# A change to a kernel

A Trainium2 kernel in raw Bass. Each change is traced through the code before it is run; then its result is given, and at the end why.

## The inputs

From the reference program:

~~~python
D_MODEL = 1024
BATCH = 1
SEQ = 512
DEPTH = 1
D_MIX = D_MODEL
HEAD_DIM = 64
RWKV_WIDTH = D_MIX // 2
SB_WIDTH = D_MIX - RWKV_WIDTH
RWKV_HEADS = RWKV_WIDTH // HEAD_DIM
SB_HEADS = SB_WIDTH // HEAD_DIM
DECAY_LORA = 64
ICLR_LORA = 64
SHIFT_COLS = 3 * RWKV_WIDTH + DECAY_LORA + ICLR_LORA
RWKV_COLS = SHIFT_COLS + RWKV_WIDTH
SB_COLS = 4 * SB_WIDTH
IN_COLS = RWKV_COLS + SB_COLS
Q_BLOCK = 128
NORM_EPS = 1e-6
GN_EPS = 64e-5
N_MIXERS = 4
CHUNK = 64
CONV_K = 5
PLE_DIM = 256
GDN_QK_HEADS = 8
GDN_V_HEADS = 16
GDN_HEAD_DIM = 128
GDN_KEY_WIDTH = GDN_QK_HEADS * GDN_HEAD_DIM
GDN_VAL_WIDTH = GDN_V_HEADS * GDN_HEAD_DIM
GDN_CONV_CH = 2 * GDN_KEY_WIDTH + GDN_VAL_WIDTH
GDN_IN = GDN_CONV_CH + GDN_VAL_WIDTH + 4 * GDN_V_HEADS
M2_D_INNER = 2 * D_MODEL
M2_HEAD_DIM = 64
M2_HEADS = M2_D_INNER // M2_HEAD_DIM
M2_GROUPS = 4
M2_HEADS_PER_GROUP = M2_HEADS // M2_GROUPS
M2_STATE = 128
M2_CONV_CH = M2_D_INNER + 2 * M2_GROUPS * M2_STATE
HG_EXPAND = 128
GLA_HEADS = 4
def setup_inputs(seed=0):
    out = dict(first_inputs(seed))
    for name, value in second_inputs(seed + 1).items():
        if name != "x":
            out[name + "_2"] = value
    return out
def setup_inputs(seed=0):
    import zlib
    import numpy as np
    out = dict(_drawn_inputs(seed))
    spreads = {}
    factors = {'decay_w2': 3.48,
     'k_k': 6.434,
     'k_a': 4.229,
     'rwkv_ln_w': 4.797,
     'rwkv_ln_b': 7.968,
     'sb_norm_g': 4.571,
     'gdn_norm_w_2': 5.218,
     'moe_b_group_2': 140.477,
     'moe_b_router_2': 18.805}
    for name, (base, spread) in spreads.items():
        noise = np.random.default_rng([zlib.crc32(name.encode()), seed]).standard_normal(out[name].shape)
        drawn = base * np.exp(spread * noise) if base else spread * noise
        out[name] = jnp.asarray(drawn.astype(out[name].dtype))
    for name, factor in factors.items():
        out[name] = (out[name] * factor).astype(out[name].dtype)
    return out
~~~

## The kernel

This version passes the check below. Parts that the changes do not touch are left out, as marked.

~~~python
from contextlib import ExitStack
import math
import numpy as np
import concourse.bass as bass
from concourse import mybir
F32 = mybir.dt.float32
BF16 = mybir.dt.bfloat16
U8 = mybir.dt.uint8
U32 = mybir.dt.uint32
I32 = mybir.dt.int32
ALU = mybir.AluOpType
ACT = mybir.ActivationFunctionType
X_AXIS = mybir.AxisListType.X
P = 128
SEQ, D = 512, 1024
NT = SEQ // P
ND = D // P
HD = 64
# ... lines 19 to 29 left out
NEXP, NGRP, EPG, HID = 32, 4, 8, 256
PLE = 256
LEVELS = 7
# ... lines 33 to 38 left out
        self.per = self.names.get("per iteration")
        self.owed = 0
    def step(self, name=None):
        self.k += 1
        if name is not None:
            self.names[name] = self.k
        n, self.owed = 1 + self.owed, 0
        return self.sem, self.unit * n
# ... lines 47 to 57 left out
    def at(self, name, i=None):
        if "steps" in self.names or "per iteration" in self.names:
            return self.sem, self.value(self.names[name], i)
        return self.sem, self.value(self.names.get(name, 1), i)
# ... lines 62 to 77 left out
def repeat(ap, n):
    return ap.unsqueeze(1).to_broadcast([ap.shape[0], n, ap.shape[1]])
def build(nc, a, out, book):
# ... lines 81 to 88 left out
    hT = sb("hT", [P, ND, SEQ])
    yT = sb("yT", [P, 2 * ND, SEQ])
    W = sb("W", [P, 2, 6 * D])
    ident = sb("ident", [P, P])
    ones = sb("ones", [P, P])
# ... lines 94 to 96 left out
    LT = sb("LT", [P, P])
# ... lines 98 to 109 left out
    ps = ctx.enter_context(nc.psum_tensor("ps", [P, 8, 512], F32))
    FIXED, FSLOTS = 4, P // 2
# ... lines 112 to 116 left out
    MAXIT = (MAXT + 1) // 2
    NTAB = 2 * MAXIT + 2
    NOROW = 4096
# ... lines 120 to 122 left out
    def take(*shape):
        n = math.prod(shape)
        ap = arena[:, cut[0]:cut[0] + n]
        cut[0] += n
        assert cut[0] <= arena.shape[1], cut[0]
        if len(shape) == 2:
            return ap.rearrange("p (a b) -> p a b", a=shape[0])
        if len(shape) == 3:
            return ap.rearrange("p (a b c) -> p a b c", a=shape[0], b=shape[1])
        if len(shape) == 4:
            return ap.rearrange("p (a b c d) -> p a b c d", a=shape[0], b=shape[1], c=shape[2])
        return ap
# ... lines 135 to 139 left out
    def rows(name):
# ... lines 141 to 181 left out
    def _(act):
        act.preload_act_table_set("natural_log_exp_and_others")
        act.dma_start(crow[0:ND, :], rows("c")).then_inc(c_in, 16)
        for name, at, n in PARAMS:
# ... lines 186 to 206 left out
        for k in range(ND):
            act.wait_ge(*su_pe.at(f"x^T {k}"))
            act.activation(hT[:, k, :], ps[:, (k + 2) % 8, :], ACT.Identity, scale=gs[:, k:k + 1],
                           bias=modc[:, k:k + 1]).then_inc(*su_act.step(f"h {k}"))
        su_act.close()
    @runs("gpsimd")
    def _(pool):
        def link(ins, name=None):
            ins.then_inc(*su_pool.step(name))
            pool.wait_ge(*su_pool.last())
# ... lines 217 to 238 left out
        for lv in range(LEVELS - 1):
            half = 1 << lv
# ... lines 241 to 304 left out
        def link(ins, name=None):
            ins.then_inc(*su_dve.step(name))
            dve.wait_ge(*su_dve.last())
# ... lines 308 to 329 left out
        link(dve.scalar_tensor_tensor(out=gs, in0=modc[:, 8:16], scalar=1.0, in1=par[:, PAR_G:PAR_G + 8],
                                      op0=ALU.add, op1=ALU.mult), "scales")
# ... lines 332 to 407 left out
        t, h, mm = bank // 2, bank % 2, None
# ... lines 409 to 420 left out
        for j, c0 in enumerate(wq_cols):
# ... lines 422 to 459 left out
    def _(pe):
# ... lines 461 to 495 left out
        def body(n, last):
# ... lines 497 to 522 left out
            def remainders(h):
                pe.wait_ge(*rw_dve.at(f"sb sp {h}", n))
                for j in range(NT):
                    o = OFF[j]
                    pe.matmul(ZP[h][:, o:o + WID[j]], NGE2[:], spl[h][:, o:o + WID[j]], start=False, stop=(j == NT - 1),
                              skip_group_check=True)
# ... lines 529 to 532 left out
                pe.matmul(ZP[h][:, OFF[1] + 2 * P:OFF[1] + 3 * P], NON[:], wt[:, h, 2 * P:3 * P], start=False, stop=True,
                          skip_group_check=True)
                pe.matmul(ZP[h][:, OFF[0] + 2 * P:OFF[0] + 4 * P], NON[:], wt[:, h, 0:2 * P], start=False, stop=True,
                          skip_group_check=True).then_inc(*rw_pe.step(f"sb R {h}"))
# ... lines 537 to 609 left out
            for lv in range(1, LEVELS):
                top, joined = lv == LEVELS - 1, lv == LEVELS - 2
# ... lines 612 to 676 left out
            for c in range(NT):
# ... lines 678 to 704 left out
                for part in range(2):
                    for h in range(2):
                        r = slice(h * HD, h * HD + HD)
                        of = tok[:, c, 2, r] if part else U[:, r]
                        mm = pe.matmul(ps[r, 7, cs], of, Q[:, h, c, 2 * part + 1, :], start=(c == 0 and part == 0), stop=(part == 1),
                                       skip_group_check=True)
# ... lines 711 to 731 left out
        def link(ins, name=None):
            ins.then_inc(*S.step(name))
            act.wait_ge(*S.last())
        after(act, SETUP[:2])
        S = lo_act
# ... lines 737 to 752 left out
        S = rw_act
# ... lines 754 to 861 left out
        def link(ins, name=None):
            ins.then_inc(*S.step(name))
            pool.wait_ge(*S.last())
        after(pool, SETUP)
        S = lo_pool
# ... lines 867 to 879 left out
        S = rw_pool
# ... lines 881 to 898 left out
    def _(dve):
        def link(ins, name=None):
            ins.then_inc(*S.step(name))
            dve.wait_ge(*S.last())
# ... lines 903 to 905 left out
        S = lo_dve
# ... lines 907 to 909 left out
        link(dve.scalar_tensor_tensor(out=lora, in0=lora, scalar=mu, in1=loraraw[:, 1:SEQ + 1], op0=ALU.mult, op1=ALU.add))
# ... lines 911 to 921 left out
        S = rw_dve
        rw_dve.credit(dve)
        def body(n, last):
# ... lines 925 to 992 left out
            def turned(lv):
                for h in range(2):
                    dve.wait_ge(*rw_dve.at(f"T {h} {lv - 1}", n))
                    if lv == LEVELS - 2:
                        dve.transpose(Tc[:, h, :, :].rearrange("p c t -> p (c t)"), TTc[:, h, :, :].rearrange("p c t -> p (c t)"))\
                           .then_inc(*rw_dve.step(f"turned {h} {lv}"))
                        continue
                    for to, of, g in ((slice(0, P), slice(0, P), 0), (HALF[0], HALF[1], 1), (HALF[1], HALF[0], 1)):
                        dve.transpose(Tc[to, h, 2 * g:2 * g + 2, :].rearrange("p c t -> p (c t)"),
                                      TTc[of, h, 2 * g:2 * g + 2, :].rearrange("p c t -> p (c t)")).then_inc(*rw_dve.step(f"turned {h} {lv}"))
# ... lines 1003 to 1098 left out
    def _(act):
        def keep_xT(t):
            act.wait_ge(*o1_pe.at(f"x^T {t}"))
            act.activation(hT[:, :, t * P:(t + 1) * P], ps[:, 2 * t:2 * t + 2, :].rearrange("p b (k c) -> p (b k) c", k=4), ACT.Copy)\
               .then_inc(*o1_act.step(f"hT {t}"))
# ... lines 1104 to 1121 left out
        def link(ins, name=None):
            ins.then_inc(*o1_dve.step(name))
            dve.wait_ge(*o1_dve.last())
# ... lines 1125 to 1187 left out
    gate_rows = nc.dram_tensor("gate_rows", (HD, SEQ), F32, kind="Internal").ap()
# ... lines 1189 to 1192 left out
    first = Stage(steps("first_head_products"), steps("first_head_vector"), steps("first_head_scalar"))
# ... lines 1194 to 1213 left out
    def _(sp):
        sp.wait_ge(*o1_pe.at("y 3 1"))
        qkv_cols = ((0, 0, P), (P, D, P), (2 * P, 2 * D, 2 * P))
        for dst, c0, each in qkv_cols:
# ... lines 1218 to 1226 left out
        for d in range(2):
            rows = gate_rows.flatten().rearrange("(a n) -> a n", a=1)[:, 48 * d * SEQ:(48 * d + 2) * SEQ]
            sp.dma_start(XD[:, 2 * d:2 * d + 2, :].rearrange("p b t -> p (b t)"), rows.to_broadcast([P, 2 * SEQ])).then_inc(gr_in.sem, 16)
        sp.wait_ge(*first.pe.at("projected"))
        for dst, c0, each in qkv_cols:
# ... lines 1232 to 1234 left out
        def gate_sums_in(n):
            for d in range(2):
                at = slice((48 * d + 2 * n) * SEQ, (48 * d + 2 * n + 2) * SEQ) if isinstance(n, int) else bass.ds(n * 2 * SEQ + 48 * SEQ * d, 2 * SEQ)
                rows = gate_rows.flatten().rearrange("(a n) -> a n", a=1)[:, at]
# ... lines 1239 to 1257 left out
    def _(pe):
# ... lines 1259 to 1261 left out
        def gate_sums():
# ... lines 1263 to 1271 left out
            mm.then_inc(*ab_pe.step("rows"))
            ab_pe.close()
        def project(s, j, half):
            k0 = PLACE[j]
            if half == 0:
# ... lines 1277 to 1281 left out
                if k0 < 2 and s.ago:
                    pe.wait_ge(*s.ago.act.at("v tokens", s.ago.i))
# ... lines 1284 to 1289 left out
        def z_part(s, t, ks=range(ND)):
            if t == 0 and ks[0] == 0:
                pe.wait_ge(*(gz_in.at("in", s.ago.i) if s.ago else (gz0_in, 16)))
                pe.wait_ge(*s.act.at("norm ln 0", s.i))
                pe.wait_ge(*s.act.at("norm ln 1", s.i))
            for k in ks:
                mm = pe.matmul(ps[:, 4 if t < 2 else 1, 256 * (t % 2):256 * (t % 2) + 256], hT[:, k, t * P:(t + 1) * P],
                               wz[:, k, :], start=(k == 0), stop=(k == ND - 1))
            if t % 2 and ks[-1] == ND - 1:
                mm.then_inc(*s.pe.step("z half" if t == 1 else "z"))
# ... lines 1300 to 1310 left out
        def solved(s, st):
            cc = blocks(st)
            if st == 0:
                pe.wait_ge(*s.ago.dve.at(f"T 1 {LEVELS - 1}", s.ago.i))
                pe.wait_ge(*s.ago.act.at("v tokens", s.ago.i))
                pe.wait_ge(*s.ago.act.at("k tokens", s.ago.i))
# ... lines 1317 to 1341 left out
        def norm(s, j):
# ... lines 1343 to 1345 left out
            if not s.ago:
                pe.wait_ge(*ab_act.at("rows"))
            pe.matmul(ps[:, 3 + PLACE[j], :], ones[:], ctmp[j], start=True, stop=True).then_inc(*s.pe.step(f"norm {j}"))
# ... lines 1349 to 1361 left out
        def v_tokens(s):
# ... lines 1363 to 1369 left out
            mm.then_inc(*s.pe.step("v tokens"))
        def k_tokens(s):
# ... lines 1372 to 1375 left out
            mm.then_inc(*s.pe.step("k tokens"))
# ... lines 1377 to 1387 left out
        def levels(s, scan):
            for lv in range(1, LEVELS):
                top, joined = lv == LEVELS - 1, lv == LEVELS - 2
                for st in range(3):
                    if st < 2:
# ... lines 1393 to 1411 left out
                        if top:
                            pe.wait_ge(*s.act.at(("k tokens", "v tokens")[g], s.i))
                            pe.nop().then_inc(admitted, 1)
                            for m in (0, 2, 1, 3, 4, 6, 5, 7):
                                q = HALF[m % 4 // 2]
                                mm = pe.matmul(small((4, 7)[g], m)[q, :], TTgc[q, g, m, :], ident[q, q], start=True, stop=True)
                            mm.then_inc(*s.pe.step(f"Tt {g} {lv}"))
                    if st == 0 and lv == 1:
                        z_part(s, 2, range(3))
                    if st == 0 and joined:
                        z_part(s, 3, range(2))
                    if st == 1 and top:
# ... lines 1424 to 1431 stand in the diff
                        if not top:
                            pe.wait_ge(*s.dve.at(f"turned {g} {lv}", s.i))
                        pe.nop().then_inc(admitted, 1)
                        for m in (0, 2, 1, 3, 4, 6, 5, 7):
                            if joined:
# ... lines 1437 to 1535 left out
    def _(act):
        def link(ins, S, name=None):
            ins.then_inc(*S.step(name))
            act.wait_ge(*S.last())
        after(act, OUT1)
        S = ab_act
# ... lines 1542 to 1551 left out
        def gate_sums():
            act.wait_ge(*ab_pe.at("rows"))
            for d in range(2):
                r = slice(32 * d, 32 * d + 32)
                act.activation(gcT[r, :], ps[r, 2 + d, :], ACT.Copy).then_inc(*S.step("rows"))
# ... lines 1557 to 1577 left out
        def decay(s, c):
# ... lines 1579 to 1582 left out
            for b in range(4):
                act.activation(at[:, b, :], at[:, b, :], ACT.Abs, bias=pcg[:, 0, c, b:b + 1]).then_inc(*s.act.step(f"abs {c}"))
# ... lines 1585 to 1631 left out
        def keep_y(s, e, ago):
            if ago and s.i == 0:
                return s.act.skip(f"ago y {e}")
            kind = "ago " if ago else ""
            act.wait_ge(*s.pe.at(f"{kind}o^T {e}", s.i))
            k = 2 * ((LOOPS if s.i is None else s.i) - (1 if ago else 0)) + e
            act.activation(yT[:, k, :], ps[:, 3 + e, :], ACT.Copy, scale=nw[:, 0:1]).then_inc(*s.act.step(f"{kind}y {e}"))
# ... lines 1639 to 1750 left out
    def _(dve):
        def link(ins, S, name=None):
            ins.then_inc(*S.step(name))
            dve.wait_ge(*S.last())
        after(dve, OUT1)
        S = ab_dve
# ... lines 1757 to 1779 left out
            link(dve.tensor_tensor(pre[:, 5, :, :], pre[:, 6, :, :], pre[:, 3, :, :], ALU.subtract), S, "sums")
# ... lines 1781 to 1794 left out
            link(dve.tensor_scalar(pcg[:, 0:3, :, :].rearrange("p q t (d e) -> p (q t d) e", d=2), src, 1.0, None, ALU.mult), s.dve, "columns")
# ... lines 1796 to 1896 left out
        def attention(s, c, of):
            dve.wait_ge(*of.act.at(f"D {c}", of.i))
            dve.wait_ge(*of.dve.at("qk masked", of.i))
            for d in range(2):
                dve.tensor_tensor(attnT[:, c, 2 * d:2 * d + 2, :], XD[:, 2 * d:2 * d + 2, c * P:c * P + P],
                                  repeat(qkm[:, c, d, :], 2), ALU.mult).then_inc(*s.dve.step(f"attention {c}"))
# ... lines 1903 to 1906 left out
        def put_blocks(s, g, lv):
# ... lines 1908 to 1910 left out
            if lv < LEVELS - 2:
                dve.wait_ge(*s.dve.at(f"T {g} {lv}", s.i))
                dve.transpose(Tgc[:, g, :, :].rearrange("p m t -> p (m t)"), TTgc[:, g, :, :].rearrange("p m t -> p (m t)"))\
                   .then_inc(*s.dve.step(f"turned {g} {lv + 1}"))
        k_, q_, v0, v1 = ORDER
        def first_level(s, g):
# ... lines 1917 to 1920 left out
            for q in HALF:
                dve.copy_predicated(Tgc[q, g, :, :].rearrange("p (c b) t -> p c b t", c=2), first_block[q, :, :].unsqueeze(1).to_broadcast([HD, 2, 4, HD]),
                                    Nn[q, 2 * g:2 * g + 2, :, q]).then_inc(*s.dve.step(f"turned {g} 1"))
            dve.wait_ge(*s.dve.at(f"turned {g} 1", s.i))
# ... lines 1925 to 2037 left out
    lng, lnb = take(2, D), take(2, D)
    stats = take(NT, 2, 6)
    mv = take(NT, 2)
# ... lines 2041 to 2047 stand in the diff
    e8, e8b, eq8, oh1, oh2 = [take(NT, EPG) for _ in range(5)]
    gmax, gsum4, v1, v2, dd, wa, wb = [take(NT) for _ in range(7)]
    pick = take(2, NT, NEXP)
    both = take(NT, NEXP)
    cnt, starts, held_by, key, pos, big, code = [take(NEXP) for _ in range(7)]
# ... lines 2053 to 2056 left out
    nf = take(1)
# ... lines 2058 to 2060 left out
    pkf, rkf = take(2 * NT, FIXED), take(2 * NT)
# ... lines 2062 to 2068 left out
    xg = yTall[:, 0:2 * D].rearrange("p (b d) -> p b d", b=2)
    xgT = yTall[:, 2 * D:4 * D].rearrange("p (b k t) -> p b k t", b=2, k=ND)
    yrow = yTall[:, 4 * D:6 * D].rearrange("p (b d) -> p b d", b=2)
    Ak = yTall[:, 6 * D:7 * D].rearrange("p (j r) -> p j r", j=2 * NT)
    Bk = yTall[:, 7 * D:7 * D + 2 * NT * NTAB].rearrange("p (j n) -> p j n", j=2 * NT)
# ... lines 2074 to 2076 left out
    idxu = sb("idxu", [P, NTAB], U32)
    idxf = sb("idxf", [P, 2], U32)
    etab = sb("etab", [1, 2 * NTAB], I32)
    nit = sb("nit", [1, 1], I32)
# ... lines 2081 to 2086 left out
    o2_pe, o2_dve, o2_act, o2_pool = steps("out2_products"), steps("out2_vector"), steps("out2_scalar"), steps("out2_pool")
    o2_in = [sem(f"out2_weights_in{s}") for s in range(3)]
    ln_in, rt_in, x2_out, p_in = sem("layernorm_in"), sem("router_in"), sem("x2_rows_out"), sem("p_in")
    KW = ND * HID
    NL = NGRP + NEXP
# ... lines 2092 to 2098 left out
    def weights(b, j, lane, of=piece):
# ... lines 2100 to 2106 left out
    def layernorm(dve, act_steps, S, t, which, name, eps, halves, parts=1):
        def link(ins, n=None):
            ins.then_inc(*S.step(n))
            dve.wait_ge(*S.last())
# ... lines 2111 to 2116 left out
        link(dve.scalar_tensor_tensor(out=xtok[:, t, :], in0=xtok[:, t, :], scalar=mv[:, t, 0:1], in1=lng[:, which, :],
                                      op0=ALU.subtract, op1=ALU.mult))
        dve.wait_ge(*act_steps.at(f"{name} rstd {t}"))
        for i in range(parts):
            cols = slice(D // parts * i, D // parts * (i + 1))
            dve.scalar_tensor_tensor(out=xtok[:, t, cols], in0=xtok[:, t, cols], scalar=lrs[:, t:t + 1], in1=lnb[:, which, cols],
                                     op0=ALU.mult, op1=ALU.add).then_inc(*S.step(f"{name} {t}" if i == parts - 1 else f"{name} {t} half"))
# ... lines 2124 to 2130 left out
    def _(sp):
# ... lines 2132 to 2134 left out
        def keep_rows(t):
            sp.wait_ge(*o2_dve.at(f"x2 {t}"))
# ... lines 2137 to 2139 left out
        for c in range(4):
# ... lines 2141 to 2145 left out
            if c == 3:
                sp.wait_ge(*o2_pe.at("y 0"))
            sp.dma_start(ring[c % 3], w_out2[:, 4 * c:4 * c + 4, :]).then_inc(o2_in[c % 3], 16)
        for w in range(2):
            for dst, name in ((lng, "ln_g_2"), (lnb, "ln_b_2")):
                sp.dma_start(dst[:, w, :], flat(name)[:, w * D:(w + 1) * D].to_broadcast([P, D])).then_inc(ln_in, 16)
# ... lines 2152 to 2158 stand in the diff
        fixed_load(1, 1)
        sp.wait_ge(*o2_pe.at("y 2"))
        fixed_load(1, 2)
        for t in range(NT - 1):
            keep_rows(t)
        sp.wait_ge(*o2_pe.at(f"h {NT - 1}"))
        fixed_load(1, 0)
        keep_rows(NT - 1)
        sp.wait_ge(*o2_pe.at("logits"))
        fixed_load(0, 0)
        sp.dma_start(ptok, a["p_2"][0, 0].rearrange("(t p) c -> p t c", p=P)).then_inc(p_in, 16)
    @runs("tensor")
    def _(pe):
        def turn_x2(t):
# ... lines 2173 to 2187 stand in the diff
            for t in range(NT):
                if c == 3 and t == NT - 1:
                    turn_x2(0)
                for h in range(2):
# ... lines 2192 to 2196 left out
                                       stop=(c == 3 and k == 3))
                    if c == 3:
                        mm.then_inc(*o2_pe.step(f"h {t}" if h else f"half {t}"))
            if c < 3:
# ... lines 2201 to 2217 stand in the diff
        pe.matmul(ps[:, 7, 0:NT * NEXP], LT[:], both.rearrange("p t e -> p (t e)"), start=False, stop=True, skip_group_check=True)\
          .then_inc(*o2_pe.step("ranks"))
        for k in range(2):
            pe.wait_ge(*o2_dve.at(f"fixed rows {k}"))
            for j in range(NT * k, NT * k + NT):
                mm = pe.matmul(ps[0:FSLOTS, 6, 0:FIXED], rows_a[:, j, :], rows_b[:, j, :], start=(j == 0), stop=(j == 2 * NT - 1))
        mm.then_inc(*o2_pe.step("fixed indices"))
        pe.wait_ge(*o2_dve.at("compared"))
        pe.matmul(ps[:, 5, 0:NEXP], ones[0:NEXP, :], cmpd[0:NEXP, :], start=True, stop=True).then_inc(*o2_pe.step("order"))
        pe.wait_ge(*o2_dve.at("table ends"))
        for lane in range(2):
            mm = pe.matmul(ps[0:1, 4, NTAB * lane:NTAB * lane + NTAB], etf[:, lane:lane + 1], ident[:, 0:NTAB], start=True, stop=True)
        mm.then_inc(*o2_pe.step("table"))
# ... lines 2231 to 2236 stand in the diff
        after(act, GDN)
        rsqrt_of(act, o2_dve, o2_act, 0, "x2")
        rsqrt_of(act, o2_dve, o2_act, 1, "x2")
        keep_xT(0)
        rsqrt_of(act, o2_dve, o2_act, 2, "x2")
        keep_xT(1)
        keep_xT(2)
# ... lines 2244 to 2256 stand in the diff
        act.activation(dd, dd, ACT.Exp).then_inc(*o2_act.step("exp experts"))
        o2_act.close()
    @runs("gpsimd")
    def _(pool):
        after(pool, GDN)
        for j in range(EPG):
            pool.memset(desc[:, j:j + 1], float(EPG - j)).then_inc(*o2_pool.step())
        pool.iota(iota, [[1, P]], base=0, channel_multiplier=0, allow_small_or_imprecise_dtypes=True).then_inc(*o2_pool.step())
        for at, base, step in ((64, 0, 24), (0, 8, 24), (32, 16, 24), (96, 96, 8)):
            pool.iota(slot_rank[:, at:at + 32].rearrange("p (e j) -> p e j", j=4), [[1, 8], [step, 4]], base=base, channel_multiplier=0,
                      allow_small_or_imprecise_dtypes=True).then_inc(*o2_pool.step())
        for at, base in ((0, 0), (32, 8)):
            pool.iota(slot_fixed[:, at:at + 32].rearrange("p (e j) -> p e j", j=4), [[1, 8], [16, 4]], base=base, channel_multiplier=0,
                      allow_small_or_imprecise_dtypes=True).then_inc(*o2_pool.step())
        pool.iota(tok8, [[P, 2 * NT]], base=-NOROW, channel_multiplier=1, allow_small_or_imprecise_dtypes=True).then_inc(*o2_pool.step())
# ... lines 2272 to 2274 left out
        pool.memset(held_by[:, 0:FIXED], float(FSLOTS)).then_inc(*o2_pool.step("constants"))
        pool.wait_ge(*o2_pe.at(f"h {NT - 1}"))
        pool.memset(xg, 0.0).then_inc(*o2_pool.step("token rows zeroed"))
        o2_pool.close()
    ex = {e: steps(f"experts_{n}") for e, n in (("pe", "products"), ("dve", "vector"), ("act", "scalar"), ("pool", "pool"))}
    ex0 = {e: steps(f"fixed_tiles_{n}") for e, n in (("pe", "products"), ("dve", "vector"), ("act", "scalar"), ("pool", "pool"))}
    ex_w = [[steps(f"experts_{n}_in{b}", 16) for b in range(2)] for n in KINDS]
    ex_g = [sem(f"experts_tokens_in{b}") for b in range(2)]
    ex_y = [sem(f"experts_rows_out{b}") for b in range(2)]
    fixed_g = [sem(f"fixed_tokens_in{b}") for b in range(2)]
# ... lines 2285 to 2288 left out
        S = of_tile("dve", i)
# ... lines 2290 to 2294 left out
        S = of_tile("dve", i)
# ... lines 2296 to 2300 left out
    def keep_y(dve, b, i):
        S = of_tile("dve", i)
        dve.wait_ge(*of_tile("pe", i).at(f"down {b}", i))
        if i is not None:
            dve.wait_ge(ex_y[b], 16 * (i + 1))
        for h in range(2):
            dve.tensor_copy(yrow[:, b, 512 * h:512 * h + 512], ps[:, 5 + h, :]).then_inc(*S.step(f"y {b}"))
    @runs("vector")
    def _(dve):
        def link(ins, name=None):
            ins.then_inc(*o2_dve.step(name))
            dve.wait_ge(*o2_dve.last())
# ... lines 2313 to 2320 left out
        for t in range(NT):
            def add_mixed(h):
                hs = slice(512 * h, 512 * h + 512)
                dve.wait_ge(*o2_pe.at(f"h {t}" if h else f"half {t}"))
# ... lines 2325 to 2332 stand in the diff
        def by_group(ap):
            return ap.rearrange("p t (g j) -> p t g j", g=NGRP)
        def over_experts(ap):
            return ap.unsqueeze(3).to_broadcast([P, NT, NGRP, EPG])
        def over_groups(ap):
            return ap.unsqueeze(2).to_broadcast([P, NT, NGRP, EPG])
        ROUND = 1.5 * 2.0 ** 23
        def nearest(out, x):
            link(dve.tensor_scalar(out, x, ROUND, ROUND, ALU.add, ALU.subtract))
        link(dve.tensor_reduce(gmax, gl, X_AXIS, ALU.max))
        link(dve.tensor_tensor(gex, gl, bcast(gmax, NGRP), ALU.subtract))
        link(dve.scalar_tensor_tensor(out=geq, in0=gex, scalar=0.0, in1=repeat(desc[:, 0:NGRP], NT), op0=ALU.is_equal, op1=ALU.mult),
             "shifted groups")
# ... lines 2346 to 2350 left out
        link(dve.scalar_tensor_tensor(out=e8b, in0=oh1, scalar=-1e30, in1=e8, op0=ALU.mult, op1=ALU.add))
        first_max(oh2, e8b, v2, eq8, EPG)
        link(dve.tensor_tensor(e8b, oh1, oh2, ALU.add))
        link(dve.tensor_tensor(by_group(both), over_experts(ohg), over_groups(e8b), ALU.mult), "picks")
        for k, oh in ((0, oh1), (1, oh2)):
            dve.tensor_tensor(by_group(pick[:, k, :, :]), over_experts(ohg), over_groups(oh), ALU.mult).then_inc(*o2_dve.step())
        dve.wait_ge(*o2_dve.last())
        pick8 = pick.rearrange("p k t e -> p (k t) e")
# ... lines 2359 to 2373 stand in the diff
        link(dve.tensor_tensor(cmpd[0:NEXP, :], key[0:NEXP, :], ident[0:NEXP, 0:NEXP], ALU.mult))
        link(dve.tensor_reduce(keyc[0:NEXP, :], cmpd[0:NEXP, :], X_AXIS, ALU.add))
        link(dve.tensor_scalar(cmpd[0:NEXP, :], key[0:NEXP, :], keyc[0:NEXP, 0:1], None, ALU.is_lt), "compared")
        dve.wait_ge(*o2_pe.at("fixed indices"))
        for lane in range(2):
            dve.tensor_scalar(idxf[FSLOTS * lane:FSLOTS * lane + FSLOTS, :], ps[0:FSLOTS, 6, lane:FIXED:2], float(NOROW), None, ALU.add)\
               .then_inc(*o2_dve.step("fixed tokens"))
        place = ps[:, 5, 0:NEXP]
        dve.wait_ge(*o2_pe.at("order"))
        link(dve.scalar_tensor_tensor(out=cm[:, 0, :], in0=place, scalar=float(BIG), in1=cnt, op0=ALU.is_lt, op1=ALU.mult))
        link(dve.tensor_tensor(cm[:, 1, :], cnt, cm[:, 0, :], ALU.subtract))
        for L, m in ((0, 96), (1, 32)):
            dve.tensor_scalar(tiles2[:, L, :], cm[:, L, :], (m - 1) / 2, 1.0 / m, ALU.add, ALU.mult).then_inc(*o2_dve.step())
        dve.wait_ge(*o2_dve.last())
        nearest(tiles2, tiles2)
        for L in range(2):
            dve.tensor_tensor_scan(ends2[:, L, :], ones[:, 0:NEXP], tiles2[:, L, :], 0.0, ALU.mult, ALU.add).then_inc(*o2_dve.step())
        dve.wait_ge(*o2_dve.last())
        link(dve.tensor_scalar(cmpt, ends2, pidx[:, 0:1], None, ALU.is_le))
# ... lines 2393 to 2399 stand in the diff
        link(dve.tensor_tensor(starts2, ends2, tiles2, ALU.subtract))
        link(dve.scalar_tensor_tensor(out=starts, in0=starts2[:, 0, :], scalar=1024.0, in1=starts2[:, 1, :], op0=ALU.add, op1=ALU.subtract))
        link(dve.tensor_tensor(starts, starts, big, ALU.mult))
        link(dve.tensor_tensor(code, starts, starts2[:, 1, :], ALU.add))
        for k in range(2):
            dve.tensor_tensor(picked[:, NT * k:NT * k + NT, :], pick[:, k, :, :], ranks, ALU.mult).then_inc(*o2_dve.step())
        dve.wait_ge(*o2_dve.last())
        link(dve.tensor_reduce(rk, picked, X_AXIS, ALU.add))
        link(dve.tensor_reduce(lim, pick8[:, :, 0:FIXED], X_AXIS, ALU.add))
        link(dve.scalar_tensor_tensor(out=rd, in0=lim, scalar=-float(FSLOTS), in1=rk, op0=ALU.mult, op1=ALU.add))
# ... lines 2410 to 2413 left out
        link(dve.scalar_tensor_tensor(out=st_, in0=ia, scalar=-1024.0, in1=st_, op0=ALU.mult, op1=ALU.add))
# ... lines 2415 to 2422 left out
        link(dve.tensor_tensor(pk_, rd, qk_, ALU.subtract))
        link(dve.tensor_scalar(ia, ia, -96.0, 96.0, ALU.mult, ALU.add))
        link(dve.tensor_tensor(pk_, pk_, ia, ALU.add))
        link(dve.tensor_tensor(Ak, repeat(slot_rank, 2 * NT), bcast(pk_, P), ALU.is_equal))
        link(dve.tensor_tensor(Bk, repeat(iota[:, 0:NTAB], 2 * NT), bcast(st_, NTAB), ALU.is_equal))
        link(dve.tensor_tensor(Bk, Bk, bcast(tok8, NTAB), ALU.mult), "rows")
# ... lines 2429 to 2436 stand in the diff
        link(dve.tensor_scalar(wb, dd, 1.0, ALPHA, ALU.add, ALU.mult))
# ... lines 2438 to 2445 stand in the diff
        ex0["dve"].close()
        n_it = iterations(dve)
        S = ex["dve"]
        with dve.Fori(0, n_it) as i:
            S.begin(i)
            for b in range(2):
                clamp(dve, b, i)
                hidden(dve, b, i)
# ... lines 2454 to 2460 stand in the diff
    @runs("sync")
    def _(sp):
        def expert(tile, lane):
# ... lines 2464 to 2469 stand in the diff
            for s in loads:
                s.begin(i)
            for b in range(2):
                e = [expert(2 * i + b, lane) for lane in range(2)]
                for j in range(3):
                    if (b, j) != (0, 0):
                        sp.wait_ge(*ex0["pe"].at(f"{KINDS[j]} {b}"))
# ... lines 2477 to 2482 left out
    def _(pool):
        def column(dst, src, S, made=None):
            pool.tensor_tensor(spare2[:, 0:1], ones[:, 0:1], ones[:, 0:1], ALU.mult).then_inc(*S.step())
# ... lines 2486 to 2489 left out
            pool.tensor_tensor(spare2[:, 1:2], ones[:, 0:1], ones[:, 0:1], ALU.mult).then_inc(*S.step())
# ... lines 2491 to 2500 left out
        S = ex0["pool"]
        pool.wait_ge(*o2_dve.at("fixed tokens"))
# ... lines 2503 to 2505 left out
        pool.wait_ge(*o2_dve.at("tokens"))
        pool.wait_ge(fixed_g[0], 16)
        pool.wait_ge(*ex0["pe"].at("first xg^T"))
        gather(0, idxu[:, 0:1], S, (ex_g[0], 16))
        pool.wait_ge(fixed_g[1], 16)
        pool.wait_ge(*ex0["pe"].at("xg^T 1"))
# ... lines 2512 to 2516 left out
        S = ex["pool"]
        S.credit(pool)
        with pool.Fori(0, n_it) as i:
            S.begin(i)
            for b in range(2):
                pool.wait_ge(*ex["pe"].at(f"xg^T {b}", i if b else i - 1))
                pool.wait_ge(*ex0["pe"].end())
                pool.wait_ge(*S.last())
                gather(b, idxu[:, bass.ds(2 * i + 2 + b, 1)], S, (ex_g[b], 16))
                pool.wait_ge(ex_y[b], 16 * (i + 1))
                scatter(b, idxu[:, bass.ds(2 * i + b, 1)], S, ex["dve"].at(f"y {b}", i), (ex_y[b], 16))
# ... lines 2528 to 2535 stand in the diff
            for k in range(ND):
                for c0, m, lane in groups:
                    mm = pe.matmul(ps[c0:c0 + m, 2 + j, 0:HID], xgT[:, b, k, c0:c0 + m], weights(b, j, lane, of)[:, k, :], start=(k == 0),
# ... lines 2539 to 2544 left out
        def down(b, groups):
            for h in range(2):
                for f in range(2):
                    for c0, m, lane in groups:
                        mm = pe.matmul(ps[c0:c0 + m, 5 + h, :], hgT[:, b, f, c0:c0 + m], weights(b, 2, lane)[:, f, 512 * h:512 * h + 512],
                                       start=(f == 0), stop=(f == 1))
            return mm
# ... lines 2552 to 2572 stand in the diff
            pe.wait_ge(*ex0["act"].at(f"h^T {b}"))
            pe.wait_ge(fixed_in[2][b], 32)
# ... lines 2575 to 2580 stand in the diff
        S = ex["pe"]
        with pe.Fori(0, n_it) as i:
            S.begin(i)
            for b in range(2):
                o, n = before(b, i)
                pe.wait_ge(*ex["act"].at(f"xg^T {b}", n))
                pe.wait_ge(*ex0["act"].end())
# ... lines 2588 to 2590 left out
                pe.wait_ge(ex_g[o], 16 * (i + 1 + b))
                turn(o).then_inc(*S.step(f"xg^T {o}"))
# ... lines 2593 to 2596 left out
                pe.wait_ge(*ex0["dve"].end())
# ... lines 2598 to 2601 left out
    def _(act):
        def turned(b, S, name):
            for c in range(2):
                act.activation(xgT[:, b, 4 * c:4 * c + 4, :].rearrange("p k t -> p (k t)"), ps[:, c, :], ACT.Copy).then_inc(*S.step(name))
# ... lines 2606 to 2609 left out
        def tile(b, i):
            S, o = of_tile("act", i), 1 - b
            act.wait_ge(*of_tile("dve", i).at(f"clamped {b}", i))
            sigmoid(b, S, f"sigmoid {b}")
            act.wait_ge(*of_tile("pe", i).at(f"h^T {b}", i))
# ... lines 2615 to 2622 stand in the diff
            tile(b, None)
        ex0["act"].close()
        n_it = iterations(act)
        S = ex["act"]
# ... lines 2627 to 2642 left out
    def _(pool):
# ... lines 2644 to 2646 left out
        for b in range(2):
            pool.wait_ge(ex_g[b], 16 * n_it + 16)
            pool.wait_ge(ex_y[b], 16 * n_it + 16)
        pool.tensor_tensor(spare2[:, 2:3], ones[:, 0:1], ones[:, 0:1], ALU.mult).then_inc(*co_pool.step("rows out"))
        co_pool.close()
    @runs("sync")
    def _(sp):
# ... lines 2654 to 2657 left out
        sp.wait_ge(*co_pool.at("rows out"))
# ... lines 2659 to 2662 left out
        for t, c0, n in PARTS:
            sp.wait_ge(*fin_dve.at(f"out {t} {c0}"))
            sp.dma_start(out[0, t * P:(t + 1) * P, c0:c0 + n], xtok[:, t, c0:c0 + n]).then_inc(stores, 16)
        sp.wait_ge(stores, 16 * len(PARTS))
    @runs("tensor")
    def _(pe):
# ... lines 2669 to 2684 left out
        def turn_x(t):
            pe.wait_ge(*fin_dve.at(f"x3 {t}" if t else "x3 0 half"))
            pe.wait_ge(*fin_act.at(f"xT {t - 1}" if t else f"proj {NT - 1}"))
            for k in range(ND):
                if t == 0 and k == ND // 2:
                    mm.then_inc(*fin_pe.step("x^T 0 half"))
# ... lines 2691 to 2695 left out
        for t in range(NT):
            b0 = 2 * (t % 3)
            pe.wait_ge(*fin_act.at(f"xT {t}" if t else "xT 0 half"))
            if t >= 3:
                pe.wait_ge(*fin_dve.at(f"clamped {t - 3} 0"))
            for h in range(2):
# ... lines 2702 to 2707 left out
                mm.then_inc(*fin_pe.step(f"gate {t}" if h else f"half {t}"))
# ... lines 2709 to 2712 left out
    def _(act):
        def link(ins, name=None):
            ins.then_inc(*fin_act.step(name))
            act.wait_ge(*fin_act.last())
# ... lines 2717 to 2719 left out
        act.activation(pT, ps[:, 0:2, :], ACT.Copy).then_inc(*fin_act.step("p^T"))
        for t in range(NT):
# ... lines 2722 to 2724 left out
            if t == 0:
                act.wait_ge(*co_pool.at("rows out"))
                for i in range(NT):
                    act.dma_start(yg[:, i, 1, :], yd[SEQ + i * P:SEQ + (i + 1) * P, :]).then_inc(co_in[i][1], 16)
        def keep_x(t):
            if t == 0:
                for i in range(2):
                    act.wait_ge(*fin_pe.at("x^T 0" if i else "x^T 0 half"))
                    act.activation(xT[:, 0, 4 * i:4 * i + 4, :].rearrange("p k c -> p (k c)"), ps[:, 6 + i, :], ACT.Copy)\
                       .then_inc(*fin_act.step("xT 0" if i else "xT 0 half"))
# ... lines 2735 to 2738 left out
        def sigmoid_x(t, c0, n):
            act.wait_ge(*fin_dve.at(f"clamped {t} {c0}"))
# ... lines 2741 to 2750 left out
        for t, c0, n in PARTS:
# ... lines 2752 to 2756 left out
    def _(dve):
        def link(ins, name=None):
            ins.then_inc(*fin_dve.step(name))
            dve.wait_ge(*fin_dve.last())
        def clamp_gate(t, c0, n):
# ... lines 2762 to 2764 left out
            dve.wait_ge(*fin_pe.at(f"gate {t}" if h1 == 2 else f"half {t}"))
            link(dve.tensor_scalar(s.rearrange("p (h c) -> p h c", h=h1 - h0), ps[:, b0 + h0:b0 + h1, :], -LNCLAMP, None, ALU.max),
                 f"clamped {t} {c0}")
        def add_gated(t, c0, n):
            s = sgate[:, t % 2, c0:c0 + n]
            dve.wait_ge(*fin_act.at(f"sigmoid {t} {c0}"))
# ... lines 2771 to 2831 left out
~~~

## The check

Each version is built for the chip and then run in the instruction-level simulator with its race detector on. The run must end, and the outputs must be finite and agree with the reference within bounds. A version can fail by a data race, a semaphore race, a deadlock, NaN or inf, wrong values, a read of memory that it has not written, or a refusal by the build. The simulator fills memory that was never written with NaN and refuses most reads of bytes that still belong to an earlier tile. The race detector takes semaphore waits and drains, with what follows from them, as order. Queue order serves between TensorE's matmuls and transposes, except in the row-tile case below; on another engine it does not order a compute instruction's write after an earlier compute instruction's read, whatever the distance. It also counts as data races, when nothing orders them, two engines on one PSUM bank and 32-partition quadrant, reads included; two matmuls from different row tiles of one tiling mode into one bank and quadrant; and two Pool instructions in which different Q7 cores both read or both write the same 16 partitions, the cores being counted from each operand's start partition. A wait on an engine's compute instruction covers its earlier compute instructions. Most reads of SBUF or PSUM bytes last written under another tensor's name are refused, padding included.

## Change 1, to the kernel above

~~~diff
--- before.py
+++ after.py
@@ -1424,8 +1424,8 @@
                         z_part(s, 3, range(6, ND))
                     if st:
                         g = st - 1
-                        if g == 1 and joined:
-                            z_part(s, 3, range(2, 6))
+                        if joined:
+                            z_part(s, 3, range(2 * g + 2, 2 * g + 4))
                         pe.wait_ge(*s.act.at(f"T {g} {lv}" if top else f"V {g} {lv}", s.i))
                         if scan and lv == 1 and g == 0:
                             pe.wait_ge(*s.act.at(f"qS {NT - 1}", s.i))
@@ -2041,7 +2041,8 @@
     lrs = take(NT)
     wr = take(ND, NGRP + NEXP)
     rbc = take(1)
-    lgT = take(NT, P)
+    brow = take(NGRP + NEXP)
+    lgT = take(2, P)
     desc = take(EPG)
     ohg, gex, geq = take(NT, NGRP), take(NT, NGRP), take(NT, NGRP)
     prod = take(NT * NGRP, EPG)
@@ -2152,7 +2153,9 @@
         for dst, name, c0, n in ((wr, "moe_w_group_2", 0, NGRP), (wr, "moe_w_router_2", NGRP, NEXP)):
             sp.dma_start(dst[:, :, c0:c0 + n], a[name][0].rearrange("(k p) n -> p k n", p=P)).then_inc(rt_in, 16)
         for name, c0, n in (("moe_b_group_2", 0, NGRP), ("moe_b_router_2", NGRP, NEXP)):
-            sp.dma_start(rbc[c0:c0 + n, :], a[name][0].rearrange("(n a) -> n a", a=1)).then_inc(rt_in, 16)
+            for half in (0, HD):
+                sp.dma_start(rbc[half + c0:half + c0 + n, :], a[name][0].rearrange("(n a) -> n a", a=1)).then_inc(rt_in, 16)
+            sp.dma_start(brow[0:1, c0:c0 + n], a[name]).then_inc(rt_in, 16)
         for j in range(1, 3):
             fixed_load(0, j)
         sp.wait_ge(*o2_pe.at("y 1"))
@@ -2173,15 +2176,28 @@
             pe.wait_ge(*o2_dve.at(f"x2 {t}"))
             for k in range(ND):
                 mm = pe.transpose(ps[:, 2 * t + k // 4, P * (k % 4):P * (k % 4) + P], xtok[:, t, k * P:(k + 1) * P], ident[:])
+                if k == ND // 2 - 1:
+                    mm.then_inc(*o2_pe.step(f"x^T {t} half"))
             mm.then_inc(*o2_pe.step(f"x^T {t}"))
-        def logits(t):
-            pe.wait_ge(*o2_act.at(f"hT {t}"))
+        def side(t):
+            return slice(HD * t, HD * t + NL)
+        def logits_of_two():
+            for t in range(2):
+                pe.wait_ge(*o2_act.at(f"hT {t}"))
             for k in range(ND):
-                mm = pe.matmul(ps[0:NL, 2 * t, 0:P], wr[:, k, :], hT[:, k, t * P:(t + 1) * P], start=(k == 0), stop=(k == ND - 1))
-            mm.then_inc(*o2_pe.step(f"logits {t}"))
+                for t in range(2):
+                    mm = pe.matmul(ps[side(t), 2 * t, 0:P], wr[:, k, :], hT[:, k, t * P:(t + 1) * P], start=(k == 0), stop=(k == ND - 1))
+                    if k == ND - 1:
+                        mm.then_inc(*o2_pe.step(f"logits {t}"))
+        def bias(t):
+            pe.matmul(ps[:, 1, NL * t:NL * t + NL], ones[0:1, :], brow[0:1, :], start=True, stop=False)
+        def logits(t, lo, hi):
+            for k in range(lo, hi):
+                mm = pe.matmul(ps[:, 1, NL * t:NL * t + NL], hT[:, k, t * P:(t + 1) * P], wr[:, k, :], start=False, stop=(k == ND - 1))
+            return mm
         def turn_logits(t):
             pe.wait_ge(*o2_act.at(f"logits {t}"))
-            return pe.transpose(ps[:, 1, NL * t:NL * t + NL], lgT[0:NL, t, :], ident[0:NL, 0:NL])
+            return pe.transpose(ps[:, 1, NL * t:NL * t + NL], lgT[side(t), t, :], ident[side(t), side(t)])
         after(pe, GDN)
         for c in range(4):
             pe.wait_ge(o2_in[c % 3], 16 * (c // 3 + 1))
@@ -2201,17 +2217,27 @@
                 mm.then_inc(*o2_pe.step(f"y {c}"))
         turn_x2(1)
         turn_x2(2)
-        pe.wait_ge(rt_in, 64)
-        logits(0)
-        logits(1)
+        pe.wait_ge(rt_in, 128)
+        logits_of_two()
+        bias(2)
+        pe.wait_ge(*o2_act.at("hT 2"))
+        logits(2, 0, ND // 2)
         turn_x2(NT - 1)
-        turn_logits(0)
-        logits(2)
+        logits(2, ND // 2, ND)
+        turn_logits(0).then_inc(*o2_pe.step("turned logits 0"))
+        pe.wait_ge(*o2_pe.at("turned logits 0"))
         turn_logits(1)
-        logits(NT - 1)
-        turn_logits(2)
-        turn_logits(NT - 1).then_inc(*o2_pe.step("logits"))
+        bias(NT - 1)
+        pe.wait_ge(*o2_act.at(f"hT {NT - 1}"))
+        logits(NT - 1, 0, ND // 2)
+        pe.wait_ge(*o2_dve.at(f"hT {NT - 1}"))
+        logits(NT - 1, ND // 2, ND).then_inc(*o2_pe.step("logits"))
         pe.wait_ge(*o2_dve.at("picks"))
+        for t in range(NT - 1):
+            pe.matmul(ps[:, 3, (t + 1) * FIXED:NT * FIXED].rearrange("p (n e) -> p n e", e=FIXED), ones[:],
+                      repeat(both[:, t, 0:FIXED], NT - 1 - t), start=(t == 0), stop=False, skip_group_check=True)
+        pe.matmul(ps[:, 3, 0:NT * FIXED].rearrange("p (n e) -> p n e", e=FIXED), LT[:], both[:, :, 0:FIXED], start=False, stop=True,
+                  skip_group_check=True).then_inc(*o2_pe.step("fixed ranks"))
         for t in range(NT):
             pe.matmul(ps[:, 7, (t + 1) * NEXP:(NT + 1) * NEXP].rearrange("p (n e) -> p n e", e=NEXP), ones[:], repeat(both[:, t, :], NT - t),
                       start=(t == 0), stop=False, skip_group_check=True)
@@ -2231,6 +2257,11 @@
     @runs("scalar")
     def _(act):
         def keep_xT(t):
+            if t == NT - 1:
+                act.wait_ge(*o2_pe.at(f"x^T {t} half"))
+                act.activation(hT[:, 0:ND // 2, t * P:(t + 1) * P], ps[:, 2 * t, :].rearrange("p (k c) -> p k c", k=4), ACT.Copy)\
+                   .then_inc(*o2_act.step(f"hT {t}"))
+                return
             act.wait_ge(*o2_pe.at(f"x^T {t}"))
             act.activation(hT[:, :, t * P:(t + 1) * P], ps[:, 2 * t:2 * t + 2, :].rearrange("p b (k c) -> p (b k) c", k=4), ACT.Copy)\
                .then_inc(*o2_act.step(f"hT {t}"))
@@ -2244,13 +2275,12 @@
         rsqrt_of(act, o2_dve, o2_act, 3, "x2")
         def keep_logits(t):
             act.wait_ge(*o2_pe.at(f"logits {t}"))
-            act.activation(lgT[0:NL, t, :], ps[0:NL, 2 * t, 0:P], ACT.Identity, bias=rbc[0:NL, 0:1]).then_inc(*o2_act.step(f"logits {t}"))
-        act.wait_ge(rt_in, 64)
+            side = slice(HD * t, HD * t + NL)
+            act.activation(lgT[side, t, :], ps[side, 2 * t, 0:P], ACT.Identity, bias=rbc[side, 0:1]).then_inc(*o2_act.step(f"logits {t}"))
+        act.wait_ge(rt_in, 128)
         keep_logits(0)
         keep_logits(1)
-        keep_xT(3)
-        keep_logits(2)
-        keep_logits(3)
+        keep_xT(NT - 1)
         act.wait_ge(*o2_dve.at("shifted groups"))
         act.activation(gex, gex, ACT.Exp).then_inc(*o2_act.step("exp groups"))
         act.wait_ge(*o2_dve.at("v2 - v1"))
@@ -2325,8 +2355,11 @@
                 link(dve.scalar_tensor_tensor(out=xtok[:, t, hs], in0=xtok[:, t, hs], scalar=ALPHA, in1=ps[:, 2 * t + h, :],
                                               op0=ALU.mult, op1=ALU.add))
             layernorm(dve, o2_act, o2_dve, t, 0, "x2", LN_EPS, add_mixed)
+        dve.wait_ge(*o2_pe.at(f"x^T {NT - 1}"))
+        dve.tensor_copy(hT[:, ND // 2:ND, (NT - 1) * P:NT * P], ps[:, 2 * NT - 1, :].rearrange("p (k c) -> p k c", k=4))\
+           .then_inc(*o2_dve.step(f"hT {NT - 1}"))
         dve.wait_ge(*o2_pe.at("logits"))
-        dve.wait_ge(rt_in, 64)
+        dve.wait_ge(rt_in, 128)
         dve.wait_ge(*o2_pool.at("constants"))
         lg = ps[:, 1, 0:NT * (NGRP + NEXP)].rearrange("p (t c) -> p t c", t=NT)
         gl, el = lg[:, :, 0:NGRP], lg[:, :, NGRP:NGRP + NEXP]
@@ -2359,15 +2392,17 @@
         link(dve.tensor_tensor(rows_b, pick8[:, :, 0:FIXED], bcast(tok8, FIXED), ALU.mult))
         link(dve.tensor_tensor(dd, v2, v1, ALU.subtract), "v2 - v1")
         ranks = ps[:, 7, 0:NT * NEXP].rearrange("p (t e) -> p t e", t=NT)
-        dve.wait_ge(*o2_pe.at("ranks"))
+        dve.wait_ge(*o2_pe.at("fixed ranks"))
+        fixed_ranks = ps[:, 3, 0:NT * FIXED].rearrange("p (t e) -> p t e", t=NT)
         for k in range(2):
-            dve.tensor_tensor(pkf[:, NT * k:NT * k + NT, :], pick[:, k, :, 0:FIXED], ranks[:, :, 0:FIXED], ALU.mult).then_inc(*o2_dve.step())
+            dve.tensor_tensor(pkf[:, NT * k:NT * k + NT, :], pick[:, k, :, 0:FIXED], fixed_ranks, ALU.mult).then_inc(*o2_dve.step())
         dve.wait_ge(*o2_dve.last())
         link(dve.tensor_reduce(rkf, pkf, X_AXIS, ALU.add))
         for k in range(2):
             js = slice(NT * k, NT * k + NT)
             dve.tensor_tensor(rows_a[:, js, :], repeat(slot_fixed, NT), bcast(rkf[:, js], FSLOTS), ALU.is_equal)\
                .then_inc(*o2_dve.step(f"fixed rows {k}"))
+        dve.wait_ge(*o2_pe.at("ranks"))
         link(dve.tensor_tensor(cnt, ps[:, 7, NT * NEXP:(NT + 1) * NEXP], held_by, ALU.subtract))
         link(dve.tensor_scalar(cnt, cnt, 0.0, None, ALU.max))
         link(dve.scalar_tensor_tensor(out=key, in0=cnt, scalar=float(NEXP), in1=iota[:, 0:NEXP], op0=ALU.mult, op1=ALU.subtract))
@@ -2393,7 +2428,7 @@
         link(dve.tensor_reduce(etf, cmpt, X_AXIS, ALU.add), "table ends")
         link(dve.tensor_tensor(nf[0:1, :], ends2[0:1, 0, NEXP - 1:NEXP], ends2[0:1, 1, NEXP - 1:NEXP], ALU.max))
         link(dve.tensor_scalar(nf[0:1, :], nf[0:1, :], 0.5, 0.25, ALU.mult, ALU.add))
-        nearest(nit[:], nf[0:1, :])
+        link(dve.tensor_scalar(nit[:], nf[0:1, :], ROUND, ROUND, ALU.add, ALU.subtract), "iterations")
         dve.wait_ge(*o2_pe.at("table"))
         link(dve.tensor_scalar(etab[:], ps[0:1, 4, 0:2 * NTAB], float(NEXP - 1), None, ALU.min), "tables")
         link(dve.tensor_scalar(big, place, float(BIG), None, ALU.is_lt))
@@ -2429,8 +2464,6 @@
         ex["dve"].credit(dve)
         clamp(dve, 0, None)
         hidden(dve, 0, None)
-        dve.wait_ge(*ex0["pe"].at("indices"))
-        link(dve.tensor_scalar(idxu[:], ps[:, 7, 0:NTAB], float(NOROW), None, ALU.add), "tokens")
         dve.wait_ge(*o2_act.at("exp groups"))
         link(dve.tensor_reduce(gsum4, gex, X_AXIS, ALU.add))
         dve.wait_ge(*o2_act.at("exp experts"))
@@ -2438,8 +2471,10 @@
         link(dve.tensor_tensor(wb, wb, gsum4, ALU.mult))
         link(dve.reciprocal(wa, wb))
         link(dve.tensor_tensor(wb, wa, dd, ALU.mult))
+        keep_y(dve, 0, None)
+        dve.wait_ge(*ex0["pe"].at("indices"))
+        link(dve.tensor_scalar(idxu[:], ps[:, 7, 0:NTAB], float(NOROW), None, ALU.add), "tokens")
         o2_dve.close()
-        keep_y(dve, 0, None)
         clamp(dve, 1, None)
         hidden(dve, 1, None)
         keep_y(dve, 1, None)
@@ -2454,7 +2489,7 @@
                 keep_y(dve, b, i)
             S.close()
     def iterations(eng):
-        eng.wait_ge(*o2_dve.at("tables"))
+        eng.wait_ge(*o2_dve.at("iterations"))
         return eng.value_load(nit[0:1, 0:1], min_val=1, max_val=MAXIT)
     def before(b, i):
         return 1 - b, (i if b else i - 1)
@@ -2464,6 +2499,7 @@
             at = tile + lane * NTAB
             return sp.value_load(etab[0:1, bass.ds(at, 1)], min_val=0, max_val=NEXP - 1)
         n_it = iterations(sp)
+        sp.wait_ge(*o2_dve.at("tables"))
         for s in loads:
             s.credit(sp)
         with sp.Fori(0, n_it) as i:
@@ -2528,8 +2564,10 @@
             S.close()
     @runs("tensor")
     def _(pe):
-        def turn(b):
+        def turn(b, half=None):
             for k in range(ND):
+                if half and k == ND // 2:
+                    mm.then_inc(*half)
                 mm = pe.transpose(ps[:, k // 4, P * (k % 4):P * (k % 4) + P], xg[:, b, :].rearrange("p (c k) -> p k c", k=ND)[:, k, :], ident[:])
             return mm
         def projection(b, j, groups, of=piece):
@@ -2552,21 +2590,14 @@
         ex["pe"].credit(pe)
         S = ex0["pe"]
         pe.wait_ge(fixed_g[0], 16)
-        turn(0).then_inc(*S.step("first xg^T"))
+        turn(0, S.step("first xg^T half")).then_inc(*S.step("first xg^T"))
         for b in range(2):
             o = 1 - b
             pe.wait_ge(*ex0["act"].at("xg^T 1" if b else "first xg^T"))
             for j in range(2):
                 pe.wait_ge(fixed_in[j][b], 32)
                 projection(b, j, FIXED_GROUPS, fixed_piece).then_inc(*S.step(f"{KINDS[j]} {b}"))
-            if b == 0:
-                pe.wait_ge(*o2_dve.at("rows"))
-                for j in range(2 * NT):
-                    mm = pe.matmul(ps[:, 7, 0:NTAB], Ak[:, j, :], Bk[:, j, :], start=(j == 0), stop=(j == 2 * NT - 1))
-                mm.then_inc(*S.step("indices"))
-                pe.wait_ge(fixed_g[1], 16)
-            else:
-                pe.wait_ge(ex_g[0], 16)
+            pe.wait_ge(*((ex_g[0], 16) if b else (fixed_g[1], 16)))
             turn(o).then_inc(*S.step(f"xg^T {o}"))
             pe.wait_ge(*ex0["dve"].at(f"hidden {b}"))
             turn_hidden(b).then_inc(*S.step(f"h^T {b}"))
@@ -2575,6 +2606,11 @@
             if b:
                 pe.wait_ge(*ex0["dve"].at("y 0"))
             down(b, FIXED_GROUPS).then_inc(*S.step(f"down {b}"))
+            if b == 0:
+                pe.wait_ge(*o2_dve.at("rows"))
+                for j in range(2 * NT):
+                    mm = pe.matmul(ps[:, 7, 0:NTAB], Ak[:, j, :], Bk[:, j, :], start=(j == 0), stop=(j == 2 * NT - 1))
+                mm.then_inc(*S.step("indices"))
         S.close()
         o2_pe.close()
         n_it = iterations(pe)
@@ -2615,8 +2651,9 @@
             act.activation(hgT[:, b, :, :].rearrange("p f t -> p (f t)"), ps[:, 4, 0:2 * P], ACT.Copy).then_inc(*S.step(f"h^T {b}"))
             turned(o, S, f"xg^T {o}")
         ex["act"].credit(act)
-        act.wait_ge(*ex0["pe"].at("first xg^T"))
-        turned(0, ex0["act"], "first xg^T")
+        for c in range(2):
+            act.wait_ge(*ex0["pe"].at("first xg^T" if c else "first xg^T half"))
+            act.activation(xgT[:, 0, 4 * c:4 * c + 4, :].rearrange("p k t -> p (k t)"), ps[:, c, :], ACT.Copy).then_inc(*ex0["act"].step("first xg^T"))
         act.wait_ge(*ex0["pe"].at("gate 0"))
         act.dma_start(wpp, a["pe_w_proj_2"][0].rearrange("(k p) n -> p k n", p=P)).then_inc(fin_p_in, 16)
         for b in range(2):
~~~

### Trace

1. Hunks in order.
- `z_part(s, 3, …)` under `joined`: k ranges resplit, bank 1.
- New `brow`; `lgT` shrinks to 2 tiles.
- `rbc` loaded at partitions 0 and 64, `brow[0:1]` loaded; semaphore `rt_in`.
- PE: step "x^T t half", `logits_of_two` (banks 0, 2), `bias` and `logits` (bank 1), `turn_logits` with `side(t)`.
- PE order rewritten, `rt_in` 128, "fixed ranks" in bank 3.
- ACT `keep_xT(3)` copies bank 6 only; `keep_logits` uses `side`.
- DVE copies bank 7 into `hT`; `rt_in` 128.
- DVE reads `fixed_ranks`; the "ranks" wait moves down.
- Step "iterations" on `nit`; "tokens" moves after `keep_y`; SP waits on "tables".
- `turn(b, half)`; "indices" moves after `down(0)`; ACT's first `xgT` copy is split.

2. `z_part`. At the joined level the order is st=0 `range(2)`, st=1 (g=0) `range(2,4)`, st=2 (g=1) `range(4,6)`, then top `range(6, ND)`. Each k from 0 to 7 runs once, with start at k=0, and step "z" still fires on `ks[-1] == ND - 1`. The group already stayed open across the same levels. Most of the matmuls between lie in omitted lines.

3. `rt_in`. Two `wr` DMAs, plus 2 names × (2 `rbc` + 1 `brow`), make 8 DMAs × 16 = 128. PE, ACT and DVE all wait for 128, the full count. `rbc` is written on partitions 0–35 and 64–99, which are `side(0)` and `side(1)` with NL=36. `brow[0:1, 0:36]` is fully covered by c0=0,n=4 and c0=4,n=32.

4. `logits_of_two`. t=0 writes `ps[0:36, 0, 0:128]` and t=1 writes `ps[64:100, 2, 0:128]`; both use K=128 and differ only in column tile and bank. The waits on "hT 0" and "hT 1" cover ACT's reads of banks 0–3. ACT reads `ps[side, 2*t]` after "logits t", with input, output and bias all starting at partition 64t. While ACT reads bank 0, PE writes bank 2 and then bank 1, so no bank is shared.

5. Accumulation bits in bank 1. The columns are t·36: tile 0 at 0–35, tile 1 at 36–71, tile 2 at 72–107, tile 3 at 108–143. `bias(2)` starts a group, and `logits(2, 0, 4)` adds to it. `turn_x2(3)` writes banks 6–7 only, then `logits(2, 4, 8)` stops the group. The two transposes and `bias(3)` come after that stop; the Trainium skill, PSUM — Partial Sum Buffer, states that a start clears bits and leaves data. Nothing accumulates on columns 0–107 afterwards, and `bias(3)` is followed directly by its own eight matmuls. The values are correct.

6. Is bank 1 free for `bias(2)`? Its last ACT read is `keep_xT(0)`, covered by the "hT 0" wait. DVE's earlier read is covered by "x2 0" in `turn_x2(0)`.

7. Row tiles in bank 1. The Trainium skill, PSUM — Partial Sum Buffer, warns that different row tiles must not write one bank at once; the check counts this within one tiling mode.
- `turn_logits(0)` has K=36 at partition 0 and `turn_logits(1)` has K=36 at partition 64: same mode, different row tiles, same bank and quadrants. The line `pe.wait_ge(*o2_pe.at("turned logits 0"))`, incremented by the transpose itself, orders them.
- `bias` has K=1 at partition 0, and `logits` has K=128.
- `turn_logits(1)` is followed by `bias(3)` with no wait between. The rows start at 64 and 0, but the row counts are 36 against 1, that is a 64-row tile against a 32-row tile, with 128 columns each. On that count the tiling modes differ, the exception does not apply, and queue order serves. How the detector groups modes is not printed, so this pair keeps some risk.
- `logits(2, …)` followed by `turn_logits(0)`: both start at row 0.

8. Banks 6 and 7. `turn_x2(3)` writes k=0..3 into bank 6 and increments "x^T 3 half" at k=3; k=4..7 go to bank 7. ACT reads bank 6 after "half" while PE writes bank 7. DVE reads bank 7 after "x^T 3". The `hT` targets are k 0–3 and k 4–7 of columns 384–511, disjoint. PE waits on ACT "hT 3" before k 0–3 and on DVE "hT 3" before k 4–7. The wait on "x^T 3" also covers all earlier PE reads of `hT`. The later writes to bank 7 ("ranks") and bank 6 ("fixed indices") stand behind both "hT 3" waits.

9. Cycles. ACT runs `keep_xT(2)`, rsqrt 3, `keep_logits(0)`, `keep_logits(1)`, `keep_xT(3)`. "logits 0/1" need "hT 0/1" and PE's earlier waits, "x2 1", "x2 2" and `rt_in` among them, none of which needs a "logits" step. `turn_x2(3)` needs "x2 3", which needs rsqrt 3, which needs no logits. DVE's copy follows `layernorm` 3 and precedes its wait on "logits", which needs that copy. No cycle forms.

10. "fixed ranks". The output `ps[:, 3, 4:16]` starts at t=0, t=1 adds on 8–15 and t=2 on 12–15. The `LT` matmul overwrites 0–3, where bits are clear, and adds on 4–15. This equals `ranks[:, :, 0:FIXED]`. Bank 3's last read, `keep_xT(1)`, is covered by "hT 1". DVE reads bank 3 while PE writes bank 7, and its first read of bank 7 (`cnt`) follows the moved wait on "ranks". The next writer of bank 3 is `projection(0, 1)`, behind `fixed_g[0]`, the Pool wait on "fixed tokens", and DVE's linked steps after the `pkf` reads.

11. "iterations". The arithmetic equals `nearest`. PE formerly waited on "tables" at `iterations`, which covered DVE's read of bank 4. PE's write of bank 4 in `turn_hidden(0)` follows `ex0["dve"]` "hidden 0", later in DVE's program than the linked "tables" step, so that order survives. SP keeps a "tables" wait before reading `etab`.

12. Moved "indices" and "tokens". PE at b=0 runs the projections, `turn(1)`, waits on "hidden 0", runs `down(0)`, waits on "rows", then "indices". DVE runs "rows", `hidden(0)`, `keep_y(0)` (needs "down 0"), then waits on "indices". Pool's `gather(0)` follows "tokens" and raises `ex_g[0]`, which PE needs only at b=1. `fixed_g[1]` comes from omitted lines placed before the "tokens" wait. The last DVE read of `ranks` in bank 7 precedes "rows". `keep_y(0)` writes `yTall` columns 4096–5119, while `Ak` starts at 6144, so they are disjoint. The wait `ex_y[b]` is skipped for i=None.

13. `turn(0, half)`. The argument `S.step("first xg^T half")` is evaluated before the outer step, so it takes the lower count. It is attached to the k=3 transpose, the last in bank 0. ACT reads bank 0 while PE writes bank 1, then reads bank 1 after "first xg^T". ACT's name is set twice, as in `turned`, and keeps the second count.

14. Space. `lgT` drops 256 words per partition and `brow` adds 36, so the arena shrinks.

15. Weighing. No certain fault appears in the printed lines. The riskiest new accesses are the row-tiled writes into bank 1. The same-mode pair is closed by `pe.wait_ge(*o2_pe.at("turned logits 0"))`. The remaining pair, `turn_logits(1)` then `bias(3)`, would be a data race only if both counted as one tiling mode. The forecast is a pass.

Verdict before the run: it passes the check (chance of passing: 70 in 100).

### Result

The version passed the check. It also gave the right result on a Trainium2 chip.

## Why change 1 passed

A near version failed with a data race:

~~~text
PsumBankConflict: PSUM bank conflict (core 0): PE WRITE(ps) and the earlier PE WRITE(ps) both use PSUM bank 1, partitions 0-31, and nothing orders them: the earlier instruction is PE instruction #6116 and engine PE is only synchronized with PE instructions through #6098. PSUM collision: two Tensor Engine matmuls from different row tiles (stationary operands at SBUF partitions 0 and 64, tiling mode 64x128) write the same PSUM bank quadrant (partitions 0-127 and 0-127) without ordering. The PE array runs different row tiles of one tiling mode concurrently; on trn2 this is NRT error 1004 (PSUM_COLLISION) at 4 or more fp32 columns per matmul and silently wrong sums at 1-2 columns.
[cut]
~~~

From that version to this one:

~~~diff
--- before.py
+++ after.py
@@ -2225,5 +2225,6 @@
         turn_x2(NT - 1)
         logits(2, ND // 2, ND)
-        turn_logits(0)
+        turn_logits(0).then_inc(*o2_pe.step("turned logits 0"))
+        pe.wait_ge(*o2_pe.at("turned logits 0"))
         turn_logits(1)
         bias(NT - 1)
~~~

The weak place is the pair of PE transposes into bank 1. `side(t)` puts their operands, `lgT[side(t), t, :]` and `ident[side(t), side(t)]`, on partitions 0–35 and 64–99, so they run in different row tiles. They write columns 0–35 and 36–71 of one bank on all 128 partitions.

The rule is in the message and in the Trainium skill, PSUM — Partial Sum Buffer: TensorE writes from different row tiles of one tiling mode into one bank and quadrant need explicit ordering; queue order and disjoint columns do not serve. Before change 1 each transpose read `lgT[0:NL, t, :]`, one row tile, so queue order sufficed.

The near version issued `turn_logits(0)` and `turn_logits(1)` back to back. Its message names bank 1, stationary partitions 0 and 64 and mode 64x128, which makes these two the likely pair. The increment on the first transpose and `pe.wait_ge(*o2_pe.at("turned logits 0"))` hold the second until the first completes. At 36 columns the message predicts error 1004 on trn2 for the near version (no chip run of it is shown).

`turn_logits(1)` followed by `bias(NT - 1)` has no wait between. With 36 rows against 1 the modes likely differ. The page also quotes a sentence of AWS's guide that has no same-mode limit, so for this pair the evidence on hardware shown here is the correct chip result.

The trace in hindsight. Step 7 decided it: it found the row tiles at partitions 0 and 64 writing bank 1 and closed them with the wait on "turned logits 0". The pass settles, for the detector, the doubt over `turn_logits(1)` then `bias(3)`; the message's "64x128" supports counting 36 rows as a 64-row mode. Resting on left-out lines: step 2 (matmuls between the `z_part` calls), steps 10 and 12 (where `fixed_g` is raised), step 11 (the bodies of `turn_hidden` and `hidden`). The mode of the one-row `bias` in step 7 was a guess.

To carry over. When a change moves matmul or transpose operands to another start partition, list the TensorE writes of the same tiling mode into the same PSUM bank and quadrant, and check, between those from different row tiles, for a wait that covers the earlier instruction or an explicit drain.
